# A change to a kernel

A Trainium2 kernel in raw Bass. Each change is traced through the code before it is run; then its result is given, and at the end why.

## The inputs

From the reference program:

~~~python
D_MODEL = 1024
BATCH = 1
SEQ = 512
DEPTH = 2
N_META = 16
BLOCK_Q = 128
MIX_WIDTH = D_MODEL // 2
V_HEAD_DIM = 64
MLA_HEADS = MIX_WIDTH // V_HEAD_DIM
QK_NOPE_DIM = 64
QK_ROPE_DIM = 32
QK_HEAD_DIM = QK_NOPE_DIM + QK_ROPE_DIM
Q_LORA_RANK = 3 * D_MODEL // 8
KV_LORA_RANK = D_MODEL // 4
ROPE_BASE = 10000.0
CONV_WIDTH = MIX_WIDTH
CONV_K = 3
S5_WIDTH = MIX_WIDTH
S5_GROUP = 16
S5_GROUPS = S5_WIDTH // S5_GROUP
S5_STATE = 64
N_BRANCH = 3
D_FF = 128 * ((8 * D_MODEL // 3 + 127) // 128)
ALPHA = (2.0 * DEPTH) ** 0.25
BETA = (8.0 * DEPTH) ** -0.25
LN_EPS = 1e-5
RMS_EPS = 1e-6
IN_SPLITS = (Q_LORA_RANK, KV_LORA_RANK, QK_ROPE_DIM, CONV_WIDTH, CONV_WIDTH, CONV_WIDTH, S5_WIDTH, N_BRANCH * D_MODEL)
D_IN = sum(IN_SPLITS)
kernel_name = "hybrid_mla_shortconv_s5_deepnorm_macaron"
~~~

The reference program's inputs, by name, type and shape:

~~~text
x: float32 [1, 512, 1024]
meta: float32 [16, 1024]
ffn1_w_gate: float32 [2, 1024, 2816]
ffn1_w_up: float32 [2, 1024, 2816]
ffn1_w_down: float32 [2, 2816, 1024]
ln1_g: float32 [2, 1024]
ln1_b: float32 [2, 1024]
w_in: float32 [2, 1024, 5792]
mla_q_norm_g: float32 [2, 384]
mla_w_uq: float32 [2, 384, 768]
mla_kv_norm_g: float32 [2, 256]
mla_w_ukv: float32 [2, 256, 1024]
mla_w_o: float32 [2, 512, 1024]
conv_w: float32 [2, 3, 512]
conv_b: float32 [2, 512]
conv_w_out: float32 [2, 512, 1024]
s5_a_re: float32 [2, 32, 64]
s5_a_im: float32 [2, 32, 64]
s5_log_dt: float32 [2, 32]
s5_b_re: float32 [2, 32, 64, 16]
s5_b_im: float32 [2, 32, 64, 16]
s5_c_re: float32 [2, 32, 16, 64]
s5_c_im: float32 [2, 32, 16, 64]
s5_d: float32 [2, 32, 16]
s5_w_glu: float32 [2, 512, 512]
s5_b_glu: float32 [2, 512]
s5_w_out: float32 [2, 512, 1024]
w_o: float32 [2, 1024, 1024]
ln2_g: float32 [2, 1024]
ln2_b: float32 [2, 1024]
ffn2_w_gate: float32 [2, 1024, 2816]
ffn2_w_up: float32 [2, 1024, 2816]
ffn2_w_down: float32 [2, 2816, 1024]
ln3_g: float32 [2, 1024]
ln3_b: float32 [2, 1024]
~~~

## The kernel

This version passes the check below. Parts that the changes do not touch are left out, as marked.

~~~python
import numpy as np
import concourse.bass as bass
from concourse import mybir
from contextlib import ExitStack
P = 128
D_MODEL, SEQ, DEPTH, N_META = 1024, 512, 2, 16
L = SEQ + N_META
HALF = L // 2
TB = 3
SUM_AT = 272
MIX = D_MODEL // 2
HEADS, NOPE, ROPE, VDIM = 8, 64, 32, 64
# ... lines 13 to 19 left out
KD, NF, MT = D_MODEL // P, D_FF // P, MIX // P
# ... lines 21 to 24 left out
KT = [(i * P, min(P, L - i * P)) for i in range((L + P - 1) // P)]
NQ = len(KT)
EDGE = KT[-1][1]
QT = [(0, EDGE)] + [(EDGE + i * P, P) for i in range(NQ - 1)]
EDGE_AT = 400
# ... lines 30 to 46 left out
WHOLE = KD // 2
FFN_TAKES = (len(PARTS) - 1) * KD + WHOLE
TAKES = 2 * FFN_TAKES + WHOLE
HALF_BANK = [(0, 2, 1, 3), (0, 2, 0, 2)]
# ... lines 51 to 58 left out
B_HEAD = B_GLU + MT
B_MERGE = B_HEAD + 4 * HEADS
# ... lines 61 to 65 left out
GROUPS_AT, UNIT_AT, DOWN_AT, UNITS, F2_COLS = {}, {}, [], [], []
for part, (f0, nf) in enumerate(PARTS):
    for q in range(nf // 2):
        GROUPS_AT[part, q] = len(F2_COLS)
# ... lines 70 to 116 left out
PC_QG, PC_KG = 48, 51
# ... lines 118 to 134 left out
def stream(l):
    return OWN if l == DEPTH - 1 else EVERY
# ... lines 137 to 142 left out
    def done(self, ins):
        ins.then_inc(self.sem, 1)
        self.n += 1
        self.wait()
    def wait(self):
        at = self.base + self.n
# ... lines 149 to 159 left out
def build(nc, t):
# ... lines 161 to 164 left out
    with ctx:
# ... lines 166 to 178 left out
        xh, _ = new("x_hi", [P, KD, L], f32r)
        xhf = xh.bitcast(f32)
        xl, o = new("x_lo", [P, KD, L], f32r)
        xlf = xl.bitcast(f32)
# ... lines 183 to 214 left out
        small, _ = new("softmax_cols", [P, 4, 2 * NQ])
# ... lines 216 to 255 left out
        V = at("v", [P, NQ, HEADS * VDIM], f32, U(36))
        PT = at("probs_T", [P, NQ, L], f32, U(41))
# ... lines 258 to 260 left out
        vb = at("v_head", [P, 2, NQ, VDIM], f32, stat_off + 3 * UNIT)
# ... lines 262 to 285 left out
        ps = ctx.enter_context(nc.psum_tensor("ps", [P, 8, 512], f32))
        apart = lambda k, sp=EVERY: ps[:, 2 * k:2 * k + 2, 0:sp.half]
        def pair(k, sp=EVERY):
            if sp.one_bank:
                return ps[:, 2 * k, :].rearrange("p (h t) -> p h t", h=2)
            return apart(k, sp)
# ... lines 292 to 294 left out
            return 2 + i % 2
        def beside_pair(i, b):
            return 3 - i % 2
        def q_pair(i, b):
            return 3 if (i, b) == (0, 0) else own_pair(i, 0) if b else own_pair(i - 1, 1)
        def k_pair(i):
            return 1 if i == 0 else beside_pair(i - 1, 1)
# ... lines 302 to 308 stand in the diff
        w_loaded = [sem(f"w_loaded{s}") for s in range(RAW)]
        w_rounded, w_split, chunk_done = sem("w_rounded"), sem("w_split"), sem("chunk_done")
        const_in, out_written = sem("const_in"), sem("out_written")
        x_ready = [sem("x_ready_a"), sem("x_ready_b")]
        z_half = [sem("z_half_a"), sem("z_half_b")]
        half_done, ln_dev, ln_root = sem("half_done"), sem("ln_dev"), sem("ln_root")
        ln_out = [sem("ln_out_a"), sem("ln_out_b")]
# ... lines 316 to 318 left out
        dve_step, passed = sem("dve_step"), sem("passed")
# ... lines 320 to 322 left out
        ln_mean, ln_var, ln_scaled, ln_hi = sem("ln_mean"), sem("ln_var"), sem("ln_scaled"), sem("ln_hi")
# ... lines 324 to 344 left out
        s_done, nb_ready, p_exp, p_ready, t_done, pt_done, pv_done, o_done = (
            sem("s_done"), sem("nb_ready"), sem("p_exp"), sem("p_ready"), sem("t_done"), sem("pt_done"),
            sem("pv_done"), sem("o_done"))
        gate_sig, merge_mul, mix_rest, mix_hi_done, mix_done = (sem("gate_sig"), sem("merge_mul"), sem("mix_rest_done"),
# ... lines 349 to 355 left out
        def wait_apart(eng, s, value):
            eng.wait_ge(s, value)
            eng.sem_inc(passed, 1)
        def loop(eng, start, end):
            eng.sem_inc(passed, 1)
            return eng.Fori(start, end)
# ... lines 362 to 366 left out
        def _(sp):
# ... lines 368 to 371 left out
            def rows(w, l, r0, nk, c0, nm):
                return w[ds(l, 1), r0:r0 + nk * P, ds(c0, nm)].rearrange("a (k p) m -> p (a k) m", p=P)
# ... lines 374 to 395 left out
            def ffn(l, b0, wg, wu, wd):
                for (f0, nf), at_ in zip(PARTS, PART_AT):
                    bu, bd = b0 + at_, b0 + at_ + 2 * nf
# ... lines 399 to 402 left out
                    with sp.Fori(0, KD // 2) as i:
                        for d in range(2):
                            load(l, bd + d, i * 2, nf * P, rows(wd, l, f0 * P, nf, (i * 2 + d) * P, P), nf)
            def ffn_crossed(l, b0, wg, wu, wd):
                def load_pair(n):
# ... lines 408 to 411 left out
                    else:
                        wait_apart(sp, w_split, l * CH + b0 + UNIT_AT[UNITS[n - 2]] + (FORMS + RAW))
# ... lines 414 to 416 left out
                for part, (f0, nf) in enumerate(PARTS):
                    for q in range(nf // 2):
                        c = b0 + GROUPS_AT[part, q]
# ... lines 420 to 478 left out
        def _(pool):
            def split(l, c, it_chunks=0):
# ... lines 481 to 483 left out
            def ffn(l, b0):
                for part, ((f0, nf), at_) in enumerate(zip(PARTS, PART_AT)):
                    with pool.Fori(1 if part == 0 else 0, nf // 2) as i:
                        for n in range(4):
                            split(l, b0 + at_ + n, i * 4)
                    with pool.Fori(0, KD // 4) as i:
                        for n in range(4):
                            split(l, b0 + at_ + 2 * nf + n, i * 4)
# ... lines 492 to 497 left out
            def norm(l, which, c0):
# ... lines 499 to 503 left out
                def rests(h):
                    cols = norm_span(at_).halves[h]
                    for k in range(KD):
                        pool.wait_ge(ln_hi, (at_ * 2 + h) * KD + (k + 1))
                        pool.wait_ge(ln_out[h], at_ * KD + (k + 1))
                        pool.tensor_tensor(xl[:, k, cols], z[:, k, cols], xhf[:, k, cols],
                                           ALU.subtract).then_inc(x_ready[h], 1)
                split(l, c0)
                split(l, c0 + 1)
                rests(0)
                split(l, c0 + 2)
                root(l, which, 1)
                split(l, c0 + 3)
                rests(1)
            pool.sem_inc(w_split, RAW)
            for c in range(SLOTS):
                split(0, c)
            for l in range(DEPTH):
                ffn(l, B_FFN1)
                norm(l, 0, B_M1)
                for c in range(B_M1 + SLOTS, B_HEAD):
                    split(l, c)
                for b0 in (B_HEAD, B_MERGE):
                    with pool.Fori(0, 4) as i:
                        for n in range(8):
                            split(l, b0 + n, i * 8)
                for c in range(B_WO, B_FFN2):
                    split(l, c)
                norm(l, 1, B_FFN2)
                for c in range(B_FFN2 + SLOTS, CH):
                    split(l, c)
                norm(l, 2, CH)
        @block.tensor
        def _(pe):
# ... lines 538 to 543 left out
            def rounded(l, c, it_chunks=0):
                pe.wait_ge(w_rounded, l * CH + it_chunks + (c + 1))
# ... lines 546 to 549 left out
            def product(out, c, k0, hi, lo, n_tiles, first, last, m=P, at=0, split=None, halves=(0, 1), behind=(),
                        sp=EVERY):
                for n, (w, x) in enumerate(((w_hi, hi), (w_hi, lo), (w_lo, hi))):
                    if 0 < n <= len(behind):
                        behind[n - 1]()
                    if n == 2 and split is not None:
                        split_ready(*split)
                    for k in range(n_tiles):
                        wk = held(w, c, (at + k) * m, (at + k + 1) * m)
                        for dst, tokens in columns(out[0:m], sp, halves):
                            ins = nc.tensor.matmul(dst, wk, x[:, k0 + k, tokens],
                                                   start=first and k == 0 and n == 0,
                                                   stop=last and k == n_tiles - 1 and n == 2)
                return ins
            def by_tiles(l, outs, c, hi, lo, ready, n0, nk=KD, halves=(0, 1), free=(), at_tile=None, then=None,
                         sp=EVERY, rests_last=False):
                for k in range(nk):
                    if k == at_tile:
                        then()
                    for j, out in enumerate(outs):
                        if k == 0:
                            rounded(l, c + j)
# ... lines 572 to 586 left out
                    for k in range(nk):
                        for dst, tokens in columns(out, sp, halves):
                            nc.tensor.matmul(dst, held(w_lo, c + j, k * P, (k + 1) * P),
                                             hi[:, k, tokens], start=False, stop=k == nk - 1)
            def first_products(l, c, x0, n):
                sp = norm_span(n)
                by_tiles(l, [pair(0, sp), pair(1, sp)], c, xh, xl, x_ready[0], x0, halves=(0,), sp=sp,
# ... lines 594 to 601 stand in the diff
                for j in (2, 3):
                    product(pair(j, sp), c + j, 0, xh, xl, KD, True, True, halves=(1,), sp=sp).then_inc(chunk_done, 1)
            def sum_over_features(src, out, sp=EVERY, by=ones):
                for h in range(2):
                    ins = nc.tensor.matmul(out[:, h], by[:], src[:, sp.halves[h]], start=True, stop=True)
                return ins
            def layer_norm_first(l, which):
# ... lines 609 to 613 left out
            def layer_norm_sums(n, h):
                pe.wait_ge(ln_sums, n * 3 + (h + 3))
                sp = norm_span(n)
                for src, bank in ((stat[:, 1], 4 + h), (stat[:, 2], 6 + h)):
                    for j in range(sp.blocks):
                        t0 = sp.halves[h].start + j * sp.tok
                        ins = nc.tensor.matmul(ps[0:sp.tok, bank, SUM_AT + j:SUM_AT + j + 1], src[:, t0:t0 + sp.tok],
                                               ones[:, 0:1], start=True, stop=True)
                    ins.then_inc(ln_stat, 1)
            def spread(n, h, src, bank):
                sp = norm_span(n)
                for j in range(sp.blocks):
                    ins = nc.tensor.transpose(ps[:, bank, j * sp.tok:(j + 1) * sp.tok],
                                              src[0:sp.tok, h, j:j + 1].to_broadcast([sp.tok, P]), ident[0:sp.tok, 0:sp.tok])
                ins.then_inc(ln_wide, 1)
            def spread_mean(n, h):
                pe.wait_ge(const_in, 16 * 5)
                pe.wait_ge(ln_mean, n * 2 + (h + 1))
                spread(n, h, tok_mean, 4 + h)
            def spread_root(n, h):
                pe.wait_ge(ln_root, n * 2 + (h + 1))
                spread(n, h, tok_root, 6 + h)
            def last_tiles(l, which, c, hi, lo, nk):
# ... lines 637 to 639 left out
                for h in range(2):
                    for d in range(WHOLE, KD):
                        if h == 0:
                            rounded(l, c + d)
# ... lines 644 to 646 left out
                        bank = HALF_BANK[h][d - WHOLE]
                        for p, (w, x) in enumerate(((w_hi, hi), (w_hi, lo), (w_lo, hi))):
                            if p == 2 and h == 0:
                                split_ready(l, c + d)
                            if p == 1 and h == 1 and d == WHOLE + 1:
                                spread_mean(n, 0)
                            for k in range(nk):
                                ins = nc.tensor.matmul(ps[:, bank, 0:sp.half], held(w, c + d, k * P, (k + 1) * P),
# ... lines 655 to 659 left out
                        if h == 1 and d == WHOLE + 1:
                            spread_root(n, 0)
            def crossed(l, unit, banks, free):
                c, g, sp = B_FFN2 + UNIT_AT[unit], l * N_CROSS + UNITS.index(unit), stream(l)
# ... lines 664 to 666 left out
                own = lambda k, cols: [v[:, k, cols] for v in (xh, xl)]
                def form(n, bank, xs, start):
                    rounded(l, c + n)
                    for i, (w, x) in enumerate(((w_hi, xs[0]), (w_hi, xs[1]), (w_lo, xs[0]))):
                        if i == 2:
                            split_ready(l, c + n)
                        for k in range(KD // 2):
                            ins = nc.tensor.matmul(ps[:, banks + bank, 0:sp.half], held(w, c + n, k * P, (k + 1) * P), x[:, k],
# ... lines 675 to 695 left out
            def crossed_group(l, part, q, a, t0):
                sp = stream(l)
                after_regular = (part, q) == (0, 1)
                def up(j):
                    k = B_FFN2 + GROUPS_AT[part, q] + ups_at(part, q)[j]
# ... lines 701 to 704 left out
                    rounded(l, k)
                    product(pair(2 + j, sp), k, 0, xh, xl, KD, True, True, split=(l, k), sp=sp).then_inc(chunk_done, 1)
# ... lines 707 to 720 left out
            def gate_up(l, bu, n0, t0, part, nf):
                if part:
                    pe.wait_ge(z_taken, t0 + 1)
                with loop(pe, 1 if part == 0 else 0, nf // 2) as i:
                    for j in range(2):
# ... lines 726 to 728 left out
                        product(pair(2 * j), c, 0, xh, xl, KD, True, True, split=(l, c, i * 4)).then_inc(chunk_done, 1)
# ... lines 730 to 732 left out
                        product(pair(2 * j + 1), c + 1, 0, xh, xl, KD, True, True, split=(l, c + 1, i * 4)).then_inc(chunk_done, 1)
            def ffn(l, b0, w):
                x0 = l * 24 + w * 16
                sp = stream(l) if w else EVERY
                for part, ((f0, nf), at_) in enumerate(zip(PARTS, PART_AT)):
                    bu, bd = b0 + at_, b0 + (DOWN_AT[part] if w else at_ + 2 * nf)
# ... lines 739 to 750 left out
                    def down(d, at_loop, hid, shift=False):
                        c = bd + d
                        pe.wait_ge(z_taken, t0 + at_loop + (d + 1))
                        if hid:
# ... lines 755 to 762 left out
                            product(pair(d % 2, sp), c, nf - 1, gh, gl, 1, False, True, at=nf - 1, sp=sp).then_inc(chunk_done, 1)
                        else:
                            rounded(l, c, at_loop)
                            product(pair(d % 2, sp), c, 0, gh, gl, nf, True, True, split=(l, c, at_loop), sp=sp).then_inc(chunk_done, 1)
# ... lines 767 to 792 left out
            def m1(l):
                pe.wait_ge(m1_taken, l * (N_M1 - 1) + SLOTS)
                first_products(l, B_M1, l * 24 + 8, l * 3)
                for n in range(SLOTS, N_M1):
# ... lines 797 to 803 left out
                    product(pair(n % 4), c, 0, xh, xl, KD, True, True, split=(l, c)).then_inc(chunk_done, 1)
# ... lines 805 to 822 left out
            def conv(l):
                for n in range(3 * MT):
# ... lines 825 to 836 left out
                    product(pair(CONV_PAIR[n]), c, 0, xh, xl, KD, True, True, split=(l, c)).then_inc(chunk_done, 1)
# ... lines 838 to 876 left out
            def glu(l):
                by_tiles(l, [pair(MT - 1 - m) for m in range(MT - 1)], B_GLU, yh, yl, y_split, l * MT, nk=MT,
                         free=[(v_taken, l * NQ + 2), (v_taken, l * NQ + 4)])
                c = B_GLU + MT - 1
                rounded(l, c)
                pe.wait_ge(v_taken, l * NQ + NQ)
                product(pair(0), c, 0, yh, yl, MT, True, True, split=(l, c)).then_inc(chunk_done, 1)
            def values(l):
# ... lines 885 to 887 left out
                for k in range(2):
                    c = B_V + k
                    split_ready(l, c)
                    for i in range(NQ):
# ... lines 892 to 899 left out
                pe.wait_ge(v_done, l * NQ + NQ)
                pe.sem_inc(chunk_done, 1)
            def heads(l):
                def make_q(i, b):
# ... lines 904 to 906 left out
                    product(pair(q_pair(i, b)), c, 0, cqh, cql, 3, True, True).then_inc(chunk_done, 1)
                def make_k(i):
# ... lines 909 to 911 left out
                    product(pair(k_pair(i)), c, 0, kvh3, kvl3, 2, True, True).then_inc(chunk_done, 1)
                def gate(i, b, part, k_there=True):
                    c = B_HEAD + 2 if b == 0 else B_HEAD + 5 + part
                    if part == 0 or b == 1:
                        rounded(l, c, i * 8)
                    if part == 0 and b == 0 and k_there:
                        pe.wait_ge(k_copied, l * HEADS + i * 2 + 2)
                    ins = product(pair(own_pair(i, b), stream(l)), c, 4 * part, xh, xl, 4, part == 0, part == 1,
                                  at=4 * part if b == 0 else 0, sp=stream(l),
                                  split=(l, c, i * 8) if part == 0 or b == 1 else None)
                    if part == 1 or b == 1:
                        ins.then_inc(chunk_done, 1)
                def branch(i, b, part):
# ... lines 925 to 928 left out
                    return product(pair(beside_pair(i, b), stream(l)), c, 2 * part, zh, zl, 2, part == 0, part == 1, at=2 * part,
                                   sp=stream(l))
                def scores(h0, b, j):
                    q0, nq = QT[j]
                    if j == 0:
                        pe.wait_ge(q_ready, h0 + (b + 1))
                        pe.wait_ge(q_copied, h0 + (b + 1))
                        pe.wait_ge(k_copied, h0 + (b + 1))
                    if j < NQ - 1:
# ... lines 938 to 944 left out
                def transposes(h0, b, j):
                    q0, nq = QT[j]
                    buf = (NQ * b + j) % 2
                    wait_apart(pe, p_ready, (h0 + b) * NQ + (j + 1))
                    wait_apart(pe, pt_done, (h0 + b) * NQ + (j + 1))
# ... lines 950 to 953 left out
                def values_ready(h0, b, tiles, last):
                    wait_apart(pe, pt_done, (h0 + b) * NQ + (tiles + 2))
                    wait_apart(pe, vb_done, h0 + (b + 1))
                    if b == 0:
                        pe.wait_ge(conv_mul, h0 + 1)
                    elif last:
                        pe.wait_ge(conv_sig, h0 + (b + 1))
                    else:
                        pe.wait_ge(q_copied, h0 + (b + 2))
                        pe.wait_ge(q_ready, h0 + (b + 2))
                both = [(k, part) for k in range(NQ) for part in range(2) if KT[k][0] < PV_AT[part + 1]]
                def values_sum(i, h0, b, blocks):
                    for k, part in blocks:
                        k0, nk = KT[k]
                        first, end = PV_AT[part:part + 2]
                        q0 = max(k0, first)
                        stop = k == NQ - 1 or KT[k + 1][0] >= end
# ... lines 971 to 976 left out
                def head(i, b, i_next, last=False, first=False):
                    h0, n0, n = l * HEADS + i * 2, l * HEADS + i_next * 2, 1 - b
                    if first:
                        gate(i, b, 1)
                    else:
                        gate(i, b, 0)
                    transposes(h0, b, 0)
                    scores(h0, b, 2)
                    transposes(h0, b, 1)
                    scores(h0, b, 3)
                    if not first:
                        gate(i, b, 1)
                        transposes(h0, b, 2)
                    branch(i, b, 0)
                    if first:
                        transposes(h0, b, 2)
                    transposes(h0, b, 3)
                    scores(h0, b, 4)
                    branch(i, b, 1).then_inc(chunk_done, 1)
# ... lines 996 to 1004 stand in the diff
                    if n == 0:
                        make_k(i_next)
                        values_ready(h0, b, NQ, last)
                        values_sum(i, h0, b, both)
                    else:
                        values_ready(h0, b, NQ - 1, last)
                        values_sum(i, h0, b, both[:1])
                        wait_apart(pe, pt_done, (h0 + b) * NQ + (NQ + 2))
                        values_sum(i, h0, b, both[1:])
# ... lines 1014 to 1019 left out
                gate(0, 0, 0, k_there=False)
                pe.wait_ge(glu_sig, l * MT + MT)
                pe.wait_ge(kr_set, l + 1)
                scores(l * HEADS, 0, 0)
                scores(l * HEADS, 0, 1)
                pe.wait_ge(k_copied, l * HEADS + 2)
                head(0, 0, 0, first=True)
                head(0, 1, 1)
                for i in range(1, HEADS // 2 - 1):
                    head(i, 0, i)
# ... lines 1030 to 1051 stand in the diff
            def w_o(l):
                pe.wait_ge(merge_mul, l * 2 * KD + (2 * KD + 1))
                by_tiles(l, [pair(0, stream(l)), pair(1, stream(l))], B_WO, mh, ml, mix_done, l * KD, sp=stream(l))
                layer_norm_first(l, 1)
                for d in range(2, WHOLE):
                    c = B_WO + d
                    rounded(l, c)
                    pe.wait_ge(z_taken, takes_at(l, 1, 0) + (d + 1))
                    product(pair(d % 2, stream(l)), c, 0, mh, ml, KD, True, True, split=(l, c), sp=stream(l)).then_inc(chunk_done, 1)
# ... lines 1061 to 1076 left out
            spread_mean(3 * DEPTH - 1, 1)
            spread_root(3 * DEPTH - 1, 1)
        @block.scalar
        def _(act):
            def ACTV(out, in_, f=ACT.Copy, **kw):
                return nc.scalar.activation(out, in_, f, **kw)
            def round_ahead(l, c, per4=0, i=None, times=1):
                c += AHEAD
                if l == DEPTH - 1 and c >= CH:
                    return
                if isinstance(i, int):
                    c, i = c + i * per4 * SLOTS, None
                n = max(COLS[c % CH], COLS[(c + (times - 1) * per4 * SLOTS) % CH])
                if c >= CH:
                    l, c = l + 1, c - CH
                assert FREE_AFTER[l * CH + c] == l * CH + c - SLOTS
                v, free = (l * len(REGULAR) + ORDER[c]) // RAW + 1, l * CH + (c + 1)
                if i is not None:
                    v, free = v + i * (per4 * SLOTS // RAW), free + i * (per4 * SLOTS)
                act.wait_ge(chunk_done, free)
                act.wait_ge(w_loaded[raw_of(c)], v * 16)
                ACTV(held(w_hi, c, 0, n), w_raw[:, raw_of(c), 0:n]).then_inc(w_rounded, 1)
            def round_at(l, c):
                for n in ROUND_AT.get(l * CH + c, ()):
                    k, wait = n - l * CH, FREE_AFTER[n] + 1 + SLOTS
                    assert k < CH
                    act.wait_ge(chunk_done, wait)
                    if k not in IS_FORM:
                        act.wait_ge(w_loaded[raw_of(k)], ((l * len(REGULAR) + ORDER[k]) // RAW + 1) * 16)
                        src = w_raw[:, raw_of(k), 0:COLS[k]]
                    else:
                        g, f = IS_FORM[k]
                        g += l * N_CROSS
                        act.wait_ge(pair_loaded[g % 2], (g // 2 + 1) * 32)
                        if f in SUM_FORM:
                            act.wait_ge(sum_made, 4 * g + (SUM_FORM.index(f) + 1))
                        src = form_of(l, k)
                    ACTV(held(w_hi, k), src).then_inc(w_rounded, 1)
            def square(l, which, k, h=None):
                n = l * 3 + which
                sp = norm_span(n)
                cols = sp.all if h is None else sp.halves[h]
                if h is None:
                    act.wait_ge(ln_dev, n + 1)
                    act.wait_ge(z_taken, takes_at(l, which, (len(PARTS) - 1) * (which != 1)) + (k + 3))
                else:
                    act.wait_ge(z_half[h], n * 4 + (k - 3) + 4 * h)
                if k == 0:
                    ins = ACTV(apart(3, sp), two(z[:, k, cols]), ACT.Square)
                else:
                    ins = ACTV(stat[:, 3 + k % 2, cols], z[:, k, cols], ACT.Square)
                ins.then_inc(ln_square, 1)
            def norm_tile(l, which, k, h):
# ... lines 1130 to 1135 left out
                if h == 0:
                    ACTV(xh[:, k, sp.halves[0]], ps[:, 1 + 2 * (k % 2), 0:sp.half], ACT.Identity,
# ... lines 1138 to 1143 left out
                ACTV(xh[:, k, sp.halves[1]], z[:, k, sp.halves[1]]).then_inc(ln_hi, 1)
# ... lines 1145 to 1150 left out
            def layer_norm(l, which, bd):
                round_ahead(l, bd)
                for d in range(1, WHOLE + 1):
                    round_ahead(l, bd + d)
                    square(l, which, d - 1)
                for k in range(4, KD):
                    square(l, which, k, 0)
                square(l, which, 4, 1)
                round_ahead(l, bd + 5)
                square(l, which, 5, 1)
                round_ahead(l, bd + 6)
# ... lines 1162 to 1170 stand in the diff
                sp = stream(l) if w else EVERY
                def gate(part, i, j, ahead=True):
                    (f0, nf), bu = PARTS[part], b0 + PART_AT[part]
                    c = bu + 2 * j
                    if ahead:
                        round_ahead(l, c, 1, i, nf // 2)
# ... lines 1177 to 1183 left out
                    round_ahead(l, c + 1, 1, i, nf // 2)
                gate(0, 0, 0, ahead=False)
# ... lines 1186 to 1188 left out
                gate(0, 0, 1)
# ... lines 1190 to 1195 left out
                for part, ((f0, nf), at_) in enumerate(zip(PARTS, PART_AT)):
                    bd = b0 + at_ + 2 * nf
                    with act.Fori(1 if part == 0 else 0, nf // 2) as i:
                        for j in range(2):
                            gate(part, i, j)
                    if w == 0 and part == 1:
                        for d in range(KD):
                            round_ahead(l, bd + d)
                            take_turned(l, d)
                    elif part < len(PARTS) - 1:
                        with act.Fori(0, KD // 4) as i:
                            for d in range(4):
                                round_ahead(l, bd + d, 1, i, KD // 4)
                    else:
                        layer_norm(l, 2 * w, bd)
            def ffn_crossed(l, b0):
                sp = stream(l)
# ... lines 1213 to 1234 left out
                def unit(part, q, what):
                    at_ = (part, q, what)
                    n = UNITS.index(at_)
                    c, g = b0 + UNIT_AT[at_], l * N_CROSS + n
# ... lines 1239 to 1243 left out
                    if part == 0:
                        for k in range(-forms_at(part, q), 2):
                            round_at(l, c + k)
                        keep()
                        for k in range(2, FORMS):
                            round_at(l, c + k)
# ... lines 1250 to 1256 left out
                    round_at(l, c)
                    copy_block(n + 1, 1)
                    round_at(l, c + 1)
                    if what:
                        keep()
                    round_at(l, c + 2)
                    copy_block(n + 1, 2)
                    for k in range(3, FORMS):
                        round_at(l, c + k)
                    if what == 0:
                        act.wait_ge(crossed_step, 5 * g + 5)
                for part, (f0, nf) in enumerate(PARTS):
                    for q in range(nf // 2):
                        c = b0 + GROUPS_AT[part, q]
                        if (part, q) == (0, 0):
                            round_turned(0)
                            round_turned(1)
# ... lines 1274 to 1282 stand in the diff
                            continue
                        unit(part, q, 0)
                        silu(2 * q, apart(0, sp), 1.0)
                        silu(2 * q + 1, apart(1, sp), -1.0)
                        if part:
                            unit(part, q, 1)
                        else:
                            for k in range(forms_at(part, q) + FORMS, FORMS + 2):
                                round_at(l, c + k)
                    if part:
                        round_hidden(part, nf - 2)
                    bd = b0 + DOWN_AT[part]
                    if part < len(PARTS) - 1:
                        for d in range(KD):
                            round_at(l, bd + d)
                layer_norm(l, 2, bd)
# ... lines 1299 to 1310 left out
            act.sem_inc(gate_sig, 2)
# ... lines 1312 to 1321 left out
            for c in range(2):
                round_ahead(0, c - AHEAD)
# ... lines 1324 to 1326 left out
            for c in range(2, SLOTS):
                round_ahead(0, c - AHEAD)
            for l in range(DEPTH):
# ... lines 1330 to 1337 left out
                for n in range(N_M1):
# ... lines 1339 to 1347 left out
                    if n:
                        round_ahead(l, c)
# ... lines 1350 to 1364 left out
                for n in range(3 * MT):
                    round_ahead(l, B_CONV + n)
# ... lines 1367 to 1376 left out
                for k in range(2):
                    round_ahead(l, B_V + k)
                for k in range(NQ):
                    act.wait_ge(v_done, l * NQ + (k + 1))
                    ACTV(V[:, k], ps[:, V_BANK[k], :]).then_inc(v_taken, 1)
                for m in range(MT):
# ... lines 1383 to 1386 left out
                    round_ahead(l, B_GLU + m)
# ... lines 1388 to 1400 left out
                def take_gate(i, b):
                    act.wait_ge(chunk_done, done_at(l, B_HEAD + 4 * b + 2) + i * 8)
                    act.wait_ge(conv_mul, l * HEADS + i * 2 + b)
                    ACTV(two(stat[:, 0, stream(l).all]), pair(own_pair(i, b), stream(l)), ACT.Tanh,
                         scale=0.5).then_inc(conv_sig, 1)
                def exps(i, b, j):
# ... lines 1407 to 1413 left out
                    ACTV(dst, src, ACT.Exp, scale=QKD ** -0.5, bias=small[0:nq, 1, col:col + 1],
                         accum_out=small[0:nq, 2, col:col + 1]).then_inc(p_exp, 1)
                def copy_t(i, b, j):
                    n, bank = (l * HEADS + i * 2 + b) * NQ + (j + 3), 2 + (NQ * b + j) % 2
# ... lines 1418 to 1430 left out
                def head(i, b, i_next, swapped=None, first=False):
# ... lines 1432 to 1437 left out
                    round_ahead(l, c, 2, i)
# ... lines 1439 to 1441 left out
                    if first:
                        act.wait_ge(glu_out, l * MT + MT)
                        act.wait_ge(v_taken, l * NQ + NQ)
# ... lines 1445 to 1447 left out
                    round_ahead(l, c + 1, 2, i)
# ... lines 1449 to 1454 left out
                    if i_next is not None:
# ... lines 1456 to 1458 left out
                        round_ahead(l, B_HEAD + 4 * (1 - b), 2, i_next)
                        if swapped is not None:
                            act.wait_ge(w_swapped, swapped)
                        round_ahead(l, B_HEAD + 4 * (1 - b) + 1, 2, i_next)
# ... lines 1463 to 1465 left out
                round_ahead(l, B_HEAD)
# ... lines 1467 to 1469 left out
                round_ahead(l, B_HEAD + 1)
# ... lines 1471 to 1475 left out
                with act.Fori(0, KD // 2) as i:
                    for n in range(4):
                        c = B_MERGE + 2 * n
                        round_ahead(l, c, 2, i, KD // 2)
                        act.wait_ge(chunk_done, done_at(l, c) + i * 8)
                        act.wait_ge(merge_mul, l * 2 * KD + i * 4 + (n + 1))
                        ACTV(two(stat[:, n % 2, stream(l).all]), pair(2 * (n % 2), stream(l)), ACT.Tanh, scale=0.5).then_inc(gate_sig, 1)
                        round_ahead(l, c + 1, 2, i, KD // 2)
# ... lines 1484 to 1486 left out
        def _(dve):
            tt, ts, stt = nc.vector.tensor_tensor, nc.vector.tensor_scalar, nc.vector.scalar_tensor_tensor
            MUL, ADD, SUB = ALU.mult, ALU.add, ALU.subtract
            def follow(ins, s, value):
                ins.then_inc(s, 1)
                dve.wait_ge(s, value)
            def split_tile(st, hi, lo, rest, after=None):
                st.done(ts(hi, rest, 1.0, None, MUL))
                return tt(lo, rest, hi.bitcast(f32), SUB)
            def layer_norm(l, which, st, scale, bd):
# ... lines 1497 to 1499 left out
                def take(k):
                    dve.wait_ge(chunk_done, done_at(l, bd + k))
                    ins = stt(two(z[:, k, sp.all]), pair(k % 2, sp), scale, two(z[:, k, sp.all]), MUL, ADD)
                    follow(ins, z_taken, t0 + (k + 3))
                def add_tile(k):
                    st.done(tt(apart(2, sp), apart(2, sp), two(z[:, k, sp.all]), ADD))
                def add_square(k, square):
                    dve.wait_ge(ln_square, n * 12 + square)
                    st.done(tt(apart(3, sp), apart(3, sp), two(stat[:, 3 + k % 2, sp.all]), ADD))
                def take_half(k, h):
                    if h == 0:
                        dve.wait_ge(half_done, n * 4 + (k - 3))
                    else:
                        dve.wait_ge(chunk_done, done_at(l, bd + k))
                    cols = sp.halves[h]
                    ins = stt(z[:, k, cols], ps[:, HALF_BANK[h][k - WHOLE], 0:sp.half], scale, z[:, k, cols], MUL, ADD)
                    follow(ins, z_half[h], n * 4 + (k - 3) + 4 * h)
                    total = ps[:, 4 + h, 0:sp.half]
                    st.done(tt(total if k < KD - 1 else stat[:, 1, cols], total, z[:, k, cols], ADD))
                def add_half_square(k, h, square):
                    cols, total = sp.halves[h], ps[:, 6 + h, 0:sp.half]
                    dve.wait_ge(ln_square, n * 12 + square)
# ... lines 1522 to 1528 left out
                st.done(ts(apart(3, sp), apart(2, sp), 1.0 / (2 * P), None, MUL))
                for k in range(KD):
                    ins = tt(two(z[:, k, sp.all]), two(z[:, k, sp.all]), apart(3, sp), SUB)
                follow(ins, ln_dev, n + 1)
                if which != 1:
                    take(0)
                st.done(ts(apart(2, sp), two(z[:, 0, sp.all]), 1.0, None, MUL))
# ... lines 1536 to 1546 left out
                    take_half(k, 0)
                add_half_square(KD - 1, 0, KD).then_inc(ln_sums, 1)
                take_half(WHOLE, 1)
                def tail(h):
                    cols = sp.halves[h]
                    mean, root = ps[:, 4 + h, 0:sp.half], ps[:, 6 + h, 0:sp.half]
                    scaled = lambda k: z[:, k, cols] if h else ps[:, 1 + 2 * (k % 2), 0:sp.half]
                    sums, squares = (ps[0:sp.tok, b + h, SUM_AT:SUM_AT + sp.blocks] for b in (4, 6))
# ... lines 1555 to 1561 stand in the diff
                    dve.wait_ge(ln_wide, n * 4 + (2 * h + 3))
                    dev = lambda k: tt(z[:, k, cols], z[:, k, cols], mean, SUB)
                    dev(0)
                    dev(1)
                    st.done(dev(2))
                    if h == 0:
                        st.done(add_half_square(4, 1, 9))
# ... lines 1569 to 1571 left out
                    for k in range(KD + 1):
                        if k < KD:
# ... lines 1574 to 1578 left out
                            stt(scaled(k), z[:, k, cols], par[:, col:col + 1], root, MUL, MUL).then_inc(ln_scaled, 1)
# ... lines 1580 to 1590 left out
            def split_hidden(f, up, sp, st):
                gate, hi, hi_read, lo = (two(v[:, f, sp.all]) for v in (glf, gh, ghf, gl))
                st.done(tt(up, gate, up, MUL))
                st.done(ts(hi, up, 1.0, None, MUL))
                tt(lo, up, hi_read, SUB).then_inc(hid_done, 1)
            def ffn(l, b0, w, st):
                sp = stream(l) if w else EVERY
                for part, ((f0, nf), at_) in enumerate(zip(PARTS, PART_AT)):
                    bu, bd = b0 + at_, b0 + at_ + 2 * nf
# ... lines 1600 to 1610 left out
                    for d in range(KD):
                        dve.wait_ge(chunk_done, done_at(l, bd + d))
                        ins = stt(two(z[:, d, sp.all]), pair(d % 2, sp), 0.5 / ALPHA, two(z[:, d, sp.all]), MUL, ADD)
                        follow(ins, z_taken, t0 + (d + 3))
# ... lines 1615 to 1618 left out
                layer_norm(l, 2 * w, st, 0.5 / ALPHA, b0 + PART_AT[-1] + 2 * PARTS[-1][1])
            def ffn_crossed(l, b0, st):
                sp, n = stream(l), l * 3 + 1
# ... lines 1622 to 1624 left out
                def turn_inputs():
# ... lines 1626 to 1628 left out
                    follow(tt(raw[:, 0], b11, b12, SUB), turned_made, l * 4 + 1)
                    follow(tt(raw[:, 1], raw[:, 0], b22, ADD), turned_made, l * 4 + 2)
                    follow(tt(raw[:, 2], b22, b12, SUB), turned_made, l * 4 + 3)
                    follow(tt(raw[:, 3], raw[:, 1], b21, SUB), turned_made, l * 4 + 4)
                def turned_rest(k):
                    dve.wait_ge(turned_hi_done, l * 4 + (k + 1))
                    stt(rest[:, k], raw[:, k], -1.0 if k == 1 else 1.0, top_[:, k], MUL, SUB).then_inc(turned_ready, 1)
                def add_weights(m, which=range(4)):
# ... lines 1637 to 1640 left out
                    for k in which:
                        before = m - 1 if k == 0 else m - 2
                        if before >= 0:
                            dve.wait_ge(w_split, l * CH + b0 + UNIT_AT[UNITS[before]] + (SUM_FORM[k] + 1 + RAW))
# ... lines 1645 to 1648 left out
                        follow(tt(s[k], a, b, ADD), sum_made, 4 * g + (k + 1))
                def hidden(part, f, c_up, up):
                    dve.wait_ge(silu_done, (l * 2 + 1) * NF + PARTS[part][0] + f + 3)
                    dve.wait_ge(chunk_done, done_at(l, c_up))
                    split_hidden(f, pair(up, sp), sp, st)
                def combine(at_, steps=range(5)):
                    c, g, what = b0 + UNIT_AT[at_], l * N_CROSS + UNITS.index(at_), at_[2]
                    bank = lambda k: ps[:, 4 * what + k, 0:sp.half]
                    own, u2, u3 = (v[:, 0:sp.half] for v in (kept, *part_sum))
                    dve.wait_ge(first_kept, g + 1)
                    for k in steps:
                        out, a, b, form = ((u2, own, bank(3), 2), (u3, u2, bank(2), 3), (bank(3), u3, bank(1), 3),
                                           (bank(2), u2, bank(2), 5), (bank(1), u2, bank(1), 6))[k]
                        dve.wait_ge(chunk_done, done_at(l, c + form))
                        follow(tt(out, a, b, ADD), crossed_step, 5 * g + (k + 1))
                def make_hidden(part, f):
                    n0 = PARTS[part][0] + f
                    for j in range(2):
                        dve.wait_ge(silu_done, (l * 2 + 1) * NF + n0 + (j + 3))
                        up = apart(2 + j, sp)
                        stt(up, up, (1.0, -1.0)[j], two(glf[:, f + j, sp.all]), MUL, MUL).then_inc(hid_made, 1)
# ... lines 1670 to 1674 left out
                for part, (f0, nf) in enumerate(PARTS):
                    bd = b0 + DOWN_AT[part]
                    t0 = takes_at(l, 2, part)
                    for q in range(nf // 2):
                        c, f = b0 + GROUPS_AT[part, q], 2 * q
                        if (part, q) == (0, 0):
                            turn_inputs()
                            turned_rest(0)
                            add_weights(0, (0, 1))
                            turned_rest(1)
                            hidden(part, 0, c + 1, 1)
                            add_weights(0, (2,))
# ... lines 1687 to 1697 stand in the diff
                            continue
                        if q:
                            make_hidden(part, f - 2)
                            rest_hidden(part, f - 2)
                        add_weights(m + 1, (0,))
                        combine(gate, (0, 1, 2))
                        add_weights(m + 1, (1, 2))
                        combine(gate, (3,))
                        add_weights(m + 1, (3,))
                        combine(gate, (4,))
                        up_unit = (part, q, 1)
                        if f < nf - 2:
                            add_weights(m + 2, (0, 1))
                            combine(up_unit, range(3))
                            add_weights(m + 2, (2,))
                            combine(up_unit, (3,))
                            add_weights(m + 2, (3,))
                            combine(up_unit, (4,))
# ... lines 1716 to 1718 left out
                        combine(up_unit)
# ... lines 1720 to 1725 left out
                    for d in range(KD):
                        dve.wait_ge(chunk_done, done_at(l, bd + d))
                        ins = stt(two(z[:, d, sp.all]), pair(d % 2, sp), 0.5 / ALPHA, two(z[:, d, sp.all]), MUL, ADD)
                        follow(ins, z_taken, t0 + (d + 3))
                layer_norm(l, 2, st, 0.5 / ALPHA, bd)
# ... lines 1731 to 1747 left out
            def s5_angles(l, st):
# ... lines 1749 to 1752 left out
                st.done(ts(q(5), q(4), TWO_PI_INV, ROUND, MUL, ADD))
                st.done(ts(q(5), q(5), ROUND, None, SUB))
                for c in (PI_A, PI_B, PI_C):
                    st.done(stt(q(4), q(5), -c, q(4), MUL, ADD))
                ts(q(4), q(4), SIN_MAX, -SIN_MAX, ALU.min, ALU.max).then_inc(trig_in, 1)
            def s5_turn(l, st):
# ... lines 1759 to 1761 left out
                st.done(ts(q(7), q(7), -2.0, 1.0, MUL, ADD))
# ... lines 1763 to 1765 left out
                for k in range(3):
# ... lines 1767 to 1772 left out
                    st.done(ts(im, q(10), 2.0, None, MUL))
                    mag = up
            def s5_coefficients(l, st):
# ... lines 1776 to 1779 left out
                st.done(ts(q(8), q(8), -0.5, 1.5, MUL, ADD))
# ... lines 1781 to 1786 left out
                st.done(ts(q(8), s5lam[:, 0], -1.0, None, ADD))
# ... lines 1788 to 1795 left out
                st.done(ts(q(11), q(8), 1.0, None, MUL))
# ... lines 1797 to 1935 left out
            def latent_tiles(l, n, st):
                src, hi, lo, k1, col = ((cqf, cqh, cql, 3, PC_QG), (kvf, kvh3, kvl3, 2, PC_KG))[n]
                for k in range(k1):
# ... lines 1939 to 1941 left out
                    stt(lo[:, k], src[:, k], g, hi[:, k].bitcast(f32), MUL, SUB).then_inc(lat_ready, 1)
# ... lines 1943 to 1960 left out
            def heads(l, st):
# ... lines 1962 to 1967 left out
                def row_max(i, b, j):
                    q0, nq = QT[j]
                    col = NQ * b + j
                    dve.wait_ge(s_done, at_head(i, b) * NQ + (j + 1))
# ... lines 1972 to 1979 left out
                def normalise(i, b, j):
                    q0, nq = QT[j]
                    col, buf = NQ * b + j, (NQ * b + j) % 2
                    dve.wait_ge(p_exp, at_head(i, b) * NQ + (j + 1))
# ... lines 1984 to 1987 left out
                def take_branch(i, b):
# ... lines 1989 to 1992 left out
                    stt(dst, two(stat[:, 0, sp.all]), 1.0, pair(beside_pair(i, b), sp), ADD, MUL).then_inc(conv_mul, 1)
# ... lines 1994 to 2029 left out
            def merge(l, st):
                sp = stream(l)
                with loop(dve, 0, KD // 2) as i:
                    st.enter(i, 6)
                    for b in range(2):
                        k = ds(i * 2 + b, 1)
                        flat = lambda ap: ap[:, k, sp.all].rearrange("p a t -> p (a t)")
                        for r in range(2):
                            n = 2 * b + r
                            dve.wait_ge(gate_sig, l * 2 * KD + i * 4 + (n + 3))
                            dve.wait_ge(chunk_done, done_at(l, B_MERGE + 2 * n + 1) + i * 8)
# ... lines 2041 to 2056 left out
            ts(ones_hi[:], ones[:], 1.0, None, MUL).then_inc(ones_set, 1)
            dve.wait_ge(table_set, 1)
            for h in range(2):
                for k in range(KD):
# ... lines 2061 to 2064 left out
                    ts(xh[:, k, HALVES[h]], z[:, k, HALVES[h]], 1.0, None, MUL).then_inc(first_hi, 1)
                    dve.wait_ge(first_hi, h * KD + k + 1)
                    tt(xl[:, k, HALVES[h]], z[:, k, HALVES[h]], xhf[:, k, HALVES[h]], SUB).then_inc(x_ready[h], 1)
# ... lines 2068 to 2149 left out
~~~

## The check

Each version is built for the chip and then run in the instruction-level simulator with its race detector on. The run must end, and the outputs must be finite and agree with the reference within bounds. A version can fail by a data race, a semaphore race, a deadlock, NaN or inf, wrong values, a read of memory that it has not written, or a refusal by the build. The simulator fills memory that was never written with NaN and refuses most reads of bytes that still belong to an earlier tile.

## Change 1, to the kernel above

~~~diff
--- before.py
+++ after.py
@@ -302,7 +302,7 @@
         def o_bank(i, b, part):
             return 2 * (own_pair(i, b) if b else beside_pair(i, b)) + part
         def edge(b, j):
-            bank, c0 = (1, EDGE_AT) if j == NQ - 1 else (2 + (NQ * b + j) % 2, j * P)
+            bank, c0 = (3 - (NQ * b + j) % 2, EDGE_AT) if j == NQ - 1 else (2 + (NQ * b + j) % 2, j * P)
             return ps[0:EDGE, bank, c0:c0 + min(QT[j][1], 32)]
         def sem(name):
             return ctx.enter_context(nc.semaphore(name))
@@ -594,8 +594,10 @@
                          free=[(z_half[1], n * 4 + (7 + j)) for j in range(2)], at_tile=KD - 2,
                          then=lambda: layer_norm_sums(n, 1) if n >= 0 else None, rests_last=n < 0)
                 rounded(l, c + 2)
-                spreads = [lambda: spread_mean(n, 1), lambda: spread_root(n, 1)] if n >= 0 else []
+                spreads = [lambda: spread_mean(n, 1)] if n >= 0 else []
                 product(pair(2, sp), c + 2, 0, xh, xl, KD, True, True, split=(l, c + 2), halves=(0,), sp=sp, behind=spreads)
+                if n >= 0:
+                    spread_root(n, 1)
                 rounded(l, c + 3)
                 product(pair(3, sp), c + 3, 0, xh, xl, KD, True, True, split=(l, c + 3), halves=(0,), sp=sp)
                 by_tiles(l, [pair(0, sp), pair(1, sp)], c, xh, xl, x_ready[1], x0, halves=(1,), sp=sp)
@@ -996,9 +998,13 @@
                     if last:
                         values_ready(h0, b, NQ - 1, last)
                         values_sum(i, h0, b, [at_ for at_ in both if at_[1] == 0])
+                        wait_apart(pe, p_exp, (h0 + b) * NQ + NQ)
+                        merge_gate(l, 0, 0, 0, 1)
                         transposes(h0, b, 4)
+                        merge_gate(l, 0, 0, 1, 3)
                         values_ready(h0, b, NQ, last)
                         values_sum(i, h0, b, [at_ for at_ in both if at_[1] == 1])
+                        merge_gate(l, 0, 0, 3, KD)
                         return
                     make_q(i_next, n)
                     transposes(h0, b, 4)
@@ -1030,22 +1036,29 @@
                     head(i, 1, i + 1)
                 head(HEADS // 2 - 1, 0, HEADS // 2 - 1)
                 head(HEADS // 2 - 1, 1, 0, last=True)
+            def merge_gate(l, i, n, k0, k1):
+                c, sp = B_MERGE + 2 * n, stream(l)
+                if k0 == 0:
+                    rounded(l, c, i * 8)
+                    pe.wait_ge(gate_sig, l * 2 * KD + i * 4 + (n + 1))
+                ins = product(pair(2 * (n % 2), sp), c, k0, xh, xl, k1 - k0, k0 == 0, k1 == KD, at=k0,
+                              split=(l, c, i * 8) if k0 == 0 else None, sp=sp)
+                if k1 == KD:
+                    ins.then_inc(chunk_done, 1)
             def merge(l):
-                with loop(pe, 0, KD // 2) as i:
+                for i in range(KD // 2):
                     for b in range(2):
                         for r, (yhi, ylo) in enumerate(((sh, sl), (oh, ol))):
                             n = 2 * b + r
                             c = B_MERGE + 2 * n
-                            rounded(l, c, i * 8)
-                            pe.wait_ge(gate_sig, l * 2 * KD + i * 4 + (n + 1))
                             if n == 1:
                                 pe.wait_ge(o_done, l * HEADS + HEADS)
                                 pe.wait_ge(conv_mul, l * HEADS + HEADS)
-                            product(pair(2 * (n % 2), stream(l)), c, 0, xh, xl, KD, True, True, split=(l, c, i * 8),
-                                    sp=stream(l)).then_inc(chunk_done, 1)
+                            if i or n:
+                                merge_gate(l, i, n, 0, KD)
                             rounded(l, c + 1, i * 8)
                             pe.wait_ge(merge_mul, l * 2 * KD + i * 4 + (n + 1))
-                            if b == 0:
+                            if i == 0 and b == 0:
                                 pe.wait_ge((s_split, o_split)[r], l * MT + MT)
                             product(pair(2 * (n % 2) + 1, stream(l)), c + 1, 0, yhi, ylo, MT, True, True, split=(l, c + 1, i * 8),
                                     sp=stream(l)).then_inc(chunk_done, 1)
@@ -1162,9 +1175,10 @@
                 for k in range(KD):
                     norm_tile(l, which, k, 0)
                     norm_out(l, which, k)
-                    if k in (1, 3):
-                        round_ahead(l, bd + {1: 7, 3: 8}[k])
-                        square(l, which, {1: 6, 3: 7}[k], 1)
+                    if k in (2, 4):
+                        square(l, which, {2: 6, 4: 7}[k], 1)
+                    if k in (5, 7):
+                        round_ahead(l, bd + {5: 7, 7: 8}[k])
                 for k in range(KD):
                     norm_tile(l, which, k, 1)
             def ffn(l, b0, w):
@@ -1274,9 +1288,9 @@
                             act.wait_ge(chunk_done, done_at(l, c))
                             silu(0, pair(0, sp), 1.0)
                             round_at(l, c + 1)
-                            round_at(l, c + 2)
                             act.wait_ge(chunk_done, done_at(l, c + 2))
                             silu(1, pair(2, sp), 1.0)
+                            round_at(l, c + 2)
                             round_turned(2)
                             round_turned(3)
                             round_at(l, c + 3)
@@ -1555,7 +1569,7 @@
                     m_, v_, t_ = (v[0:sp.tok, h, 0:sp.blocks] for v in (tok_mean, tok_root, tok_tmp))
                     dve.wait_ge(ln_stat, n * 5 + (4 + 2 * h))
                     follow(ts(m_, sums, 1.0 / D_MODEL, None, MUL), ln_mean, n * 2 + (h + 1))
-                    st.done(tt(t_, m_, m_, MUL))
+                    st.done(stt(t_, sums, 1.0 / D_MODEL, m_, MUL, MUL))
                     dve.wait_ge(ln_stat, n * 5 + (5 + 2 * h))
                     st.done(stt(v_, squares, 1.0 / D_MODEL, t_, MUL, SUB))
                     ts(v_, v_, LN_EPS / ALPHA ** 2, None, ADD).then_inc(ln_var, 1)
@@ -1687,11 +1701,13 @@
                             turned_rest(2)
                             add_weights(0, (3,))
                             turned_rest(3)
-                            hidden(part, 1, c + 3, 3)
                             continue
                         gate, m = (part, q, 0), UNITS.index((part, q, 0))
                         if part == 0:
-                            combine(gate)
+                            combine(gate, range(3))
+                            if q == 1:
+                                hidden(part, 1, b0 + GROUPS_AT[0, 0] + 3, 3)
+                            combine(gate, (3, 4))
                             add_weights(m + 1)
                             hidden(part, f, c + ups_at(part, q)[0], 2)
                             hidden(part, f + 1, c + ups_at(part, q)[1], 3)
~~~

### Trace

1. Hunks in order.
- H1 `edge`: for j = NQ-1 the PSUM bank moves from 1 to `3 - (NQ*b + j) % 2`, columns from `EDGE_AT`.
- H2 `first_products`: `spread_root(n, 1)` moves from `behind[1]` to after the whole product; bank 7, `ln_root`, `ln_wide`.
- H3 last head on PE: three pieces of `merge_gate(l, 0, 0, ...)` into `pair(0)`, a new wait on `p_exp`; `w_rounded`, `w_split`, `gate_sig`, `chunk_done`.
- H4 `merge`: unrolled; gate product through `merge_gate`, skipped for (0, 0); `s_split`/`o_split` waits only at i = 0.
- H5 ACT `layer_norm`: squares 6, 7 move to k = 2, 4; `round_ahead` of bd+7, bd+8 moves to k = 5, 7.
- H6 ACT `ffn_crossed`: `round_at(l, c + 2)` moves behind the wait for chunk c+2 and `silu(1, ...)`.
- H7 DVE `tail`: `t_` is computed from `sums` (PSUM) and `m_`.
- H8 DVE `ffn_crossed`: `hidden(0, 1, c + 3, 3)` moves into group q = 1, between steps 2 and 3 of `combine`.

2. H1. Constants: L = 528, NQ = 5, EDGE = 16, QT[4] = (400, 128). The edge of j = 4 is `ps[0:16, bank, 400:432]`. For b = 0, (0+4) % 2 = 0 gives bank 3; for b = 1, 9 % 2 = 1 gives bank 2. `copy_t` uses bank `2 + (NQ*b + j) % 2`: for b = 0, j = 3 uses bank 3 and j = 4 uses bank 2; for b = 1 the reverse. So the edge now lands in the bank that `copy_t` reads for tile j = 3. Can the PE write meet that read? `transposes(h0, b, 4)` waits `pt_done >= (h0+b)*5 + 5`. `values_ready(h0, b, NQ, ...)` waits for +7 when all five tiles are copied, so tile j gives value +(j+3), matching `n = ... + (j + 3)` in `copy_t`. A value of +5 covers tiles 0 to 2 only, not tile 3. In the last head, `values_ready(h0, b, NQ - 1, last)` waits for +6 before `transposes(h0, b, 4)`, which covers tile 3. In the other heads only `make_q(i_next, n)` stands before it. Parts of the bodies of `transposes`, `copy_t` and `make_q`, where `edge` is used and further waits may stand, are left out. The suspicion stays open: a possible bank conflict, not provable from the printed lines.

3. H2. The spread writes bank 7; the product writes half 0 of `pair(2)`, bank 4, and the next product half 0 of `pair(3)`, bank 6. The `ln_wide` increments keep their order, mean then root. `spread_root` only moves later on the same queue, with its `ln_root` wait. No accumulation group is split by it now. Closed.

4. H3. With b = 1, i = 3: `own_pair` is `2 + i % 2` = 3, `beside_pair` = 2, so gate, branch and `o_bank` use banks 4 to 7; transposes use banks 2 and 3. `pair(0)` is banks 0 and 1 (or bank 0 when `one_bank`), which scores use. The new wait `p_exp >= (h0+1)*5 + 5` is the last exp of the head, since `normalise` waits for +(j+1). This also explains H1: the edge leaves bank 1. The row-max reads precede the exps through `nb_ready`, whose lines are left out. Flags: `first` for k0 = 0, `last` for k1 = KD, tiles 0, 1–2, 3–7: eight tiles, each with three products. The `chunk_done` increment follows `branch(i, b, 1).then_inc(chunk_done, 1)`, so chunk order holds. `rounded(l, B_MERGE)` needs a chunk rounded AHEAD earlier; `gate_sig >= l*16 + 1` is met by `act.sem_inc(gate_sig, 2)` for l = 0 and by 18 ≥ 17 for l = 1. No fault found.

5. H4. The removed `loop` takes one `passed` increment, which no printed line waits on. The `o_done` and `conv_mul` waits at n = 1 still precede `pair(2)`. The `s_split` and `o_split` thresholds do not depend on i, so one wait at i = 0 covers i = 1 to 3 in PE program order. `chunk_done` still gets 8 per trip, counting for i = 0 the one of `merge_gate` in the last head. Sound.

6. H5. `round_ahead(l, bd + 7)` and `(bd + 8)` round the last chunk or chunks for the following `first_products`; they keep their mutual order, so `w_rounded` counts as before. Squares 6, 7 still come in order, values 11 and 12 of `ln_square`. The DVE waits for them in lines left out; a cycle with `ln_scaled` cannot be decided here.

7. H6. Old ACT order for group (0, 0): wait chunk c, silu 0, `round_at(c+1)`, `round_at(c+2)`, wait chunk c+2, silu 1, `round_at(c+3)`. New order puts `round_at(l, c + 2)` after `act.wait_ge(chunk_done, done_at(l, c + 2))`. Does chunk c+2 need anything this call produces? `round_at(l, c)` rounds `ROUND_AT.get(l*CH + c)`, chunks n with wait `FREE_AFTER[n] + 1 + SLOTS`. In `round_ahead`, `FREE_AFTER[x] == x - SLOTS` gives a wait of x + 1, equal to `free = l*CH + (c + 1)`, and chunk x is rounded at position x − AHEAD. So these calls round chunks ahead of the PE. Chunks c to c+3 = `B_FFN2` to `B_FFN2 + 3` belong to `first_products`; Pool splits them in `norm(l, 1, B_FFN2)` with `split(l, c0)` to `split(l, c0 + 3)`, and continues at `B_FFN2 + SLOTS`. They are rounded from `layer_norm` (H5: bd+5 to bd+8, with bd + KD = c). Chunks c+2 and c+3 finish by `product(pair(j, sp), c + j, ..., halves=(1,))`, with no wait on later roundings. The table `ROUND_AT` is left out, but the printed lines show no cycle. The order of `w_rounded` increments is unchanged.

8. H7. One PSUM tensor input, `sums`, and one SBUF input `m_`, an SBUF output: legal on VectorE. `m_` was written under `follow(..., ln_mean, ...)`, so the read is ordered. The value is (sums/1024)·m_, the same as m_². The new point: `sums` in bank 4+h is now read after `ln_mean` is incremented. PE `spread_mean`: `pe.wait_ge(ln_mean, n * 2 + (h + 1))`, then `spread(n, h, tok_mean, 4 + h)` transposes into `ps[:, 4 + h, j*tok:(j+1)*tok]`. That is the same bank, all 128 partitions, columns 0 to 263; `sums` is at columns 272 onward, partitions 0 to tok. What orders the new read against this write? PE waits only on `const_in` and `ln_mean`. The new `stt` increments the private step semaphore through `st.done`, after `ln_mean`. For h = 0, PE calls `spread_mean(n, 0)` inside `last_tiles`; its other waits there are `rounded` and `split_ready`, plus lines left out. For the final norm, `spread_mean(3*DEPTH - 1, 1)` stands at the queue's end and is gated by `ln_mean`. The first later DVE signal, `ln_var`, feeds `ln_root`, which PE awaits only in `spread_root`, after the spread of the mean. The Trainium skill, page "PSUM — Partial Sum Buffer", states that a TensorE write and a VectorE read on one bank and quadrant collide even at different columns. The old line read only SBUF after `ln_mean`. The read of bank 4+h is unordered with the transposes, from the first layer norm (n = 0, h = 0) on.

9. H8. `hidden(..., 3)` reads and writes `pair(3)`, banks 6, 7; the gate unit uses banks 0 to 3. `hid_done` order is kept: f = 1 still precedes f = 2. Whether PE's `up(1)` into `pair(3)` waits on `hid_done` lies in lines left out.

10. Weighing. Step 8 gives a missing order on every schedule, met in the first layer norm of layer 0, before attention and the crossed FFN. Step 2 is a possible second bank conflict, later. The bytes in step 8 are disjoint, so the result rests on a bank-level check, which the stated failure list includes. Forecast: a PSUM bank conflict reported as a data race between the DVE read of `sums` and the PE transposes of `spread_mean`.

Verdict before the run: it fails with a data race (chance of passing: 30 in 100).

### Result

The version failed with a data race.

~~~text
PsumBankConflict: PSUM bank conflict (core 0): PE WRITE(ps) and the earlier DVE READ(ps) both use PSUM bank 4, partitions 0-31, and nothing orders them: the earlier instruction is DVE instruction #353 and engine PE is only synchronized with DVE instructions through #352.
Prior Instruction I-26629 : DVE TensorScalarPtr wait:S[ln_mean]>=1 out=[dt.float32@token_tmp_73_set:[[6, 88], [1, 3]]] in=[dt.float32@ps_set+2320:[[4096, 88], [1, 3]], 0.0009765625, dt.float32@token_mean_71_set:[[6, 88], [1, 3]]] op0=AluOpType.mult reverse0=False op1=AluOpType.mult reverse1=False apply_transpose=False is_tensor_scalar_addr=False is_scalar_tensor_tensor=True is_tensor_tensor_scan=False negate_second_output=False  update:S[dve_step]++1
Current Instruction I-5108 :  PE Matmult wait:S[ln_mean]>=1 out=[dt.float32@ps_set+2048:[[4096, 128], [1, 88]]] in=[dt.float32@ident_57_set:[[128, 88], [1, 88]], dt.float32@token_mean_71_set:[[6, 88], [0, 128]]] start_tensor_calc=True stop_tensor_calc=True is_transpose=True tile_size=(128, 128) tile_position=(0, 0) 
~~~

## Trying a fix

Step 8 found this fault. DVE #353 is its new `stt` on `sums`; PE is synchronized only through #352, the `follow` that raises `ln_mean` to 1, and its transpose then writes bank 4. A repair must signal `ln_mean` from the last read of `sums`. Step 2 suspects a like overlap: `edge` for tile 4 needs tile 3's copy, `pt_done` +6.

~~~diff
--- before.py
+++ after.py
@@ -949,5 +949,5 @@
                     buf = (NQ * b + j) % 2
                     wait_apart(pe, p_ready, (h0 + b) * NQ + (j + 1))
-                    wait_apart(pe, pt_done, (h0 + b) * NQ + (j + 1))
+                    wait_apart(pe, pt_done, (h0 + b) * NQ + (j + (2 if j == NQ - 1 else 1)))
                     for k in range(j):
                         nc.tensor.transpose(ps[:, 2 + buf, k * P:(k + 1) * P], pr[:, buf, k * P:(k + 1) * P], ident[:])
@@ -1569,6 +1569,6 @@
                     m_, v_, t_ = (v[0:sp.tok, h, 0:sp.blocks] for v in (tok_mean, tok_root, tok_tmp))
                     dve.wait_ge(ln_stat, n * 5 + (4 + 2 * h))
-                    follow(ts(m_, sums, 1.0 / D_MODEL, None, MUL), ln_mean, n * 2 + (h + 1))
-                    st.done(stt(t_, sums, 1.0 / D_MODEL, m_, MUL, MUL))
+                    st.done(ts(m_, sums, 1.0 / D_MODEL, None, MUL))
+                    follow(stt(t_, sums, 1.0 / D_MODEL, m_, MUL, MUL), ln_mean, n * 2 + (h + 1))
                     dve.wait_ge(ln_stat, n * 5 + (5 + 2 * h))
                     st.done(stt(v_, squares, 1.0 / D_MODEL, t_, MUL, SUB))
~~~

Both reads of `sums` now precede the `ln_mean` increment that PE awaits, and the private step count and the `ln_mean` count keep their totals. The added `pt_done` requirement orders the moved edge behind tile 3's copy; it would deadlock only if that copy, in left-out code, waited for later PE work. The larger risk is a fault hidden so far in the moved `hidden` call, whose PE waits are left out, or in the moved squares. Chance of passing: 66 in 100.

The patched version passed the check.

The run confirms that raising `ln_mean` from the `stt` cures the reported conflict; the patched version was not run on a chip. The try's "must signal" is too strict: going back to `tt(t_, m_, m_, MUL)`, which reads only SBUF, would also leave no read of `sums` after `ln_mean`. PE's mean spread now waits for that `stt` too. The added `pt_done` wait rests on step 2's guess at left-out lines. No run reported that overlap. In the last head `values_ready(h0, b, NQ - 1, last)` already asks for +6, so there the added wait changes nothing.

## Why change 1 failed

Two engines on one PSUM bank and quadrant need a semaphore between them even at different columns, by the Trainium skill, page "PSUM — Partial Sum Buffer". In the original kernel `tt(t_, m_, m_, MUL)` read SBUF only, so `ln_mean` covered the last read of `sums`. By that page a chip would be harmed when the two overlap, with a collision error and wrong data read (not run).

The trace in hindsight. Step 8 decided it and holds. One remark of step 10 is false: the printed failure list names a data race but no bank-level check; the message shows that check, and it goes by bank and quadrant, not by bytes.

Step 2's possible conflict at `edge` is not settled by the runs shown: the failing run stopped at an earlier place, and the patched version adds a wait there. Left-out lines may order it already. The cycles left open in steps 6 and 7 did not occur in the patched version. Steps 2, 4, 6, 7 and 9 rested on left-out lines; step 7's "bd + KD = c" was inferred, not printed.

To carry over. When a change makes a VectorE instruction read PSUM in place of an SBUF copy, check that the increment which releases TensorE's next write to that bank and quadrant comes from the new read or is ordered after its completion, even where the columns differ.
